# A change to a kernel

A Trainium2 kernel in raw Bass. Each change is traced through the code before it is run; then its result is given, and at the end why.

## The inputs

From the reference program:

~~~python
D_MODEL = 1024
BATCH = 1
SEQ = 512
DEPTH = 2
N_A_LAYERS = DEPTH // 2
N_B_LAYERS = DEPTH - N_A_LAYERS
SSM_EXPAND = 2
D_INNER = SSM_EXPAND * D_MODEL
SSM_HEAD_DIM = 64
SSM_HEADS = D_INNER // SSM_HEAD_DIM
SSM_GROUPS = 4
SSM_STATE = 128
CONV_WIDTH = 4
CHUNK = 256
CONV_DIM = D_INNER + 2 * SSM_GROUPS * SSM_STATE
SSM_IN_DIM = D_INNER + CONV_DIM + SSM_HEADS
MLA_HEADS = 16
QK_NOPE = 64
QK_ROPE = 32
V_HEAD = 64
Q_LORA = 384
KV_LORA = 256
ROPE_BASE = 10000.0
Q_BLOCK = 128
MLA_IN_DIM = Q_LORA + MLA_HEADS * V_HEAD
EPS = 1e-6
DEPTH_2 = 1
CHUNK_2 = 128
A_WIDTH = D_MODEL
A_HEADS = 8
A_HEAD_DIM = A_WIDTH // A_HEADS
B_WIDTH = D_MODEL
B_GROUPS = 16
B_GROUP_DIM = B_WIDTH // B_GROUPS
CONV_WIDTH_2 = 3
D_FF = ((8 * D_MODEL // 3 + 127) // 128) * 128
N_IN = 2 * A_WIDTH + 3 * B_WIDTH + 2 * D_MODEL
_drawn_inputs = setup_inputs
def setup_inputs(seed=0):
    out = dict(first_inputs(seed))
    for name, value in second_inputs(seed + 1).items():
        if name != "x":
            out[name + "_2"] = value
    return out
def setup_inputs(seed=0):
    import zlib
    import numpy as np
    out = dict(_drawn_inputs(seed))
    spreads = {}
    factors = {'g_pre': 3.906,
     'ssm_conv_b': 4.161,
     'ssm_g_out': 6.064,
     'kv_g_in': 8.0,
     'kv_g_latent': 8.0,
     'mla_g_q': 8.0,
     'g_final': 82.313,
     'sgu_norm_2': 100.375,
     'sgu_b_2': 92.041,
     'ffn2_norm_2': 20.116,
     'ssm_D': 2.926,
     'ffn1_norm_2': 8.0,
     'mix_norm_2': 3.879,
     'conv_w_2': 3.138,
     'w_proj_b_2': 3.172}
    for name, (base, spread) in spreads.items():
        noise = np.random.default_rng([zlib.crc32(name.encode()), seed]).standard_normal(out[name].shape)
        drawn = base * np.exp(spread * noise) if base else spread * noise
        out[name] = __import__('jax').numpy.asarray(drawn.astype(out[name].dtype))
    for name, factor in factors.items():
        out[name] = (out[name] * factor).astype(out[name].dtype)
    return out
~~~

## The kernel

This version passes the check below. Parts that the changes do not touch are left out, as marked.

~~~python
from collections import defaultdict
from contextlib import ExitStack
import numpy as np
import concourse.bass as bass
from concourse import mybir
F32 = mybir.dt.float32
F32R = mybir.dt.float32r
BF16 = mybir.dt.bfloat16
I32 = mybir.dt.int32
ACT = mybir.ActivationFunctionType
ALU = mybir.AluOpType
AX = mybir.AxisListType
D = 1024
S = 512
KT = D // 128
EPS = 1e-6
FT = 22
NR = 4
NS = 3
AHEAD = NS - 1
N_CONST = 16
BIG = -3.0e38
SCALE = 96 ** -0.5
MAGIC = 12582912.0
PI = float(np.float32(np.pi)) - 2e-7
OFF = [0, 512, 896, 1152]
POFF = [0, 128, 384, 768]
TOFF = [0, 512, 1024, 896]
READY = [3, 1]
MLA_ORDER = [3, 4, 5, 6, 0, 1, 2, 7, 8, 9, 10]
VECS = [("g_pre0", 8), ("g_pre1", 8), ("conv_w", 96), ("conv_b", 24), ("ssm_D", 16), ("g_out", 16),
        ("kv_g_in", 8), ("kv_g_latent", 2), ("g_q", 3), ("g_final", 8), ("ffn1_norm", 8), ("mix_norm", 8),
        ("sgu_norm", 8), ("conv_w2", 24), ("ffn2_norm", 8), ("final_norm", 8), ("dt_bias", 1), ("A_log", 1),
        ("inv", 1), ("sign", 1)]
def vec_columns():
    at, out = 0, {}
    for name, n in VECS:
        out[name] = (at, n)
        at += n
    return out, at
def conv_units(g):
    return [32 + g, 36 + g] + [16 + 4 * g + j for j in range(4)]
def pair_units():
    z, out = 0, []
    for g in range(4):
        rest = conv_units(g + 1) if g < 3 else []
        for j in range(4):
            mine = []
            for i in range(2):
                if rest and not (i == 1 and j % 2 == 1):
                    mine.append(rest.pop(0))
                else:
                    mine.append(z)
                    z += 1
            out.append(mine)
    return out
def unit_order():
    seq = [("ssm_in", 40)]
    seq += [("ssm_in", n) for n in conv_units(0)]
    for units in pair_units():
        seq += [("ssm_in", n) for n in units]
    seq += [("ssm_in", 14), ("ssm_in", 15)]
    seq += [("ssm_out_a", k) for k in range(8)]
    seq += [("ssm_out_b", n) for n in range(8)]
    seq += [("kv_down", k) for k in range(4)]
    seq += [("mla_in", n) for n in MLA_ORDER]
    seq += [("ukv_v", n) for n in range(2)]
    for g in range(4):
        seq += [("qa", g), ("qb", g)]
    seq += [("mla_out", n) for n in range(8)]
    for f in ("ffn1", "ffn2"):
        for j in range(FT):
            seq += [(f + "_in", j), (f + "_in", FT + j)]
        seq += [(f + "_out", 3 * c + n) for c in range(8) for n in range(3)]
        if f == "ffn1":
            seq += [("mix_v", n) for n in range(8)]
            seq += [("mix_in", n) for n in range(8)]
            for j in range(8):
                seq += [("mix_in", 16 + j), ("mix_in", 24 + j), ("mix_in", 8 + j)]
            for j in range(8):
                seq += [("mix_in", 32 + j), ("proj_a", j), ("mix_in", 40 + j), ("proj_b", j)]
            seq += [("mix_out", n) for n in range(8)]
    return seq
def head_steps():
    out = [[("q", 0, 0), ("k", 0, 0), ("q", 0, 1)], [("q", 0, 2), ("k", 0, 1)]]
    for g in (1, 2, 3):
        out += [[("q", g, 0), ("k", g, 0)], [("q", g, 1)], [("q", g, 2)], [("k", g, 1)]]
    return out + [[], [], []]
def ssm_steps():
    steps, due, gates, no = [], [], [], 0
    def tile(n):
        nonlocal no
        no += 1
        now = [x for x in due if x[0] <= no]
        side = []
        for x in now:
            due.remove(x)
            side.append(x[1])
            if x[1][0] == "gsum":
                due.append((no + 3, ("gscale", x[1][1])))
        mine = gates[:]
        del gates[:]
        steps.append(("tile", n, mine, side))
        for what, m in mine:
            if what == "zgate" and m % 4 == 3:
                due.append((no + 1, ("gfold", m // 4)))
# ... lines 107 to 120 left out
    def unit(n):
        tile(n)
        if n < 16:
            steps.append(("zed", n))
            gates.append(("zgate", n))
        else:
            conv(n)
# ... lines 128 to 142 left out
    for q, (one, two) in enumerate(pair_units()):
# ... lines 144 to 158 left out
def turn_pieces():
    rest, out = 2 * np.pi, []
    for _ in range(4):
        e = np.floor(np.log2(rest))
        c = np.floor(rest / 2.0 ** (e - 7)) * 2.0 ** (e - 7)
        out.append(float(c))
        rest -= c
    return out + [float(np.float32(rest))]
class Sem:
    def __init__(self, handle):
        self.h = handle
        self.n = 0
    def next(self):
        self.n += 1
        return self.h, self.n
class Chain:
    def __init__(self, handle):
        self.h = handle
        self.n = 0
    def up(self):
        self.n += 1
        return self.h
class Waits:
    def __init__(self, engine):
        self.engine = engine
        self.met = {}
    def wait_ge(self, sem, value):
        if self.met.get(sem.name, 0) < value:
            self.met[sem.name] = value
            self.engine.wait_ge(sem, value)
class Banks:
    def __init__(self):
        self.bank, self.full, self.empty, self.before, self.top = {}, {}, {}, {}, {}
    def place(self, key, bank, full, empty):
        self.bank[key], self.full[key], self.empty[key] = bank, full, empty
        self.before[key] = self.top.get(bank)
        self.top[bank] = key
class Ring:
    def __init__(self, ids):
        self.ids, self.at = ids, 0
    def next(self):
        b = self.ids[self.at % len(self.ids)]
        self.at += 1
        return b
class Squares:
    def __init__(self):
        self.slot, self.square, self.folded, self.gone = {}, {}, {}, {}
        self.n, self.turn, self.last = 0, 0, [None, None]
    def add(self, key):
        self.n += 1
        self.square[key] = self.n
        if key[1]:
            i = self.turn % 2
            self.turn += 1
            self.slot[key] = i
            self.gone[key] = self.last[i]
            self.last[i] = key
    def fold(self, key):
        self.folded[key] = len(self.folded) + 1
def build(nc, dr, out):
    with ExitStack() as top:
        build_in(nc, dr, out, top)
def build_in(nc, dr, out, top):
    def sem(name):
        return top.enter_context(nc.semaphore(name))
    def sb(name, shape, dt=F32, stack=top):
        return stack.enter_context(nc.sbuf_tensor(name, shape, dt))
    raw = [sb(f"raw{i}", [128, 1024]) for i in range(NR)]
    wr = [sb(f"wr{i}", [128, 1024], F32R) for i in range(NS)]
    wl = [sb(f"wl{i}", [128, 1024], F32R) for i in range(NS)]
    XR = sb("XR", [128, KT, S], F32R)
    XL = sb("XL", [128, KT, S], F32R)
    H = sb("H", [128, KT, S])
    SQ = [sb(f"SQ{i}", [128, S]) for i in range(2)]
    ACC = sb("ACC", [128, S])
    TB = sb("TB", [128, S])
    RS = sb("RS", [128, S])
    cols, nv = vec_columns()
    vec = sb("vec", [128, nv])
    ident = sb("ident", [128, 128])
    ones = sb("ones", [128, 128])
    identb = sb("identb", [128, 128], BF16)
    mneg = sb("mneg", [128, 128], BF16)
    SV, SS, RN, RQ, RT, RP, GV, GW, GN = [sb(n, [128, 4]) for n in ("SV", "SS", "RN", "RQ", "RT", "RP", "GV", "GW",
                                                                     "GN")]
    gain2 = sb("gain2", [128, KT])
    PB = [top.enter_context(nc.psum_tensor(f"pb{i}", [128, S], F32)) for i in range(8)]
    ph = ExitStack()
    YN = sb("YN", [128, 16, S], F32, ph)
    SZ = [sb(f"SZ{i}", [128, S], F32, ph) for i in range(2)]
    ph2 = ExitStack()
    tri = sb("tri", [128, S], F32, ph2)
    pick = sb("pick", [64, 32], F32R, ph2)
    before = sb("before", [128, 128], F32, ph2)
    U = [sb(f"U{i}", [128, S + 3], F32, ph2) for i in range(2)]
    CV = [sb(f"CV{i}", [128, S], F32, ph2) for i in range(2)]
    XD = sb("XD", [128, 4, 4, 128], F32, ph2)
    BC = sb("BC", [128, 2, S], F32, ph2)
    CB = [sb(f"CB{i}", [128, 1280], F32, ph2) for i in range(2)]
    LL = [sb(f"LL{i}", [128, 2, 1664], F32, ph2) for i in range(2)]
    CH = sb("CH", [64, S], F32R, ph2)
    HQ = sb("HQ", [128, 128], F32R, ph2)
    DT, T1, T2, T3, CM = [sb(n, [128, 128], F32, ph2) for n in ("DT", "T1", "T2", "T3", "CM")]
    DTT = sb("DTT", [128, 4, 32], F32, ph2)
    NCT = sb("NCT", [128, 4, 32], F32, ph2)
    CMT = sb("CMT", [128, 4, 32], F32, ph2)
    negA = sb("negA", [128, 1], F32, ph2)
    prior = sb("prior", [128, 1], F32, ph2)
    ph2.close()
    YR = sb("YR", [128, 16, S], F32R, ph2)
    YL = sb("YL", [128, 16, S], F32R, ph2)
    ph2.close()
    ph.close()
    CQ = sb("CQ", [128, 2, 3, S], F32R, ph)
    CK = sb("CK", [128, 2, 2, S], F32R, ph)
    SG = sb("SG", [128, 8, S], F32, ph)
    VT = sb("VT", [128, 4, 1024], F32, ph)
    QT = [sb(f"QT{i}", [128, S], F32, ph) for i in range(5)]
    KH = [sb(f"KH{i}", [128, S], F32, ph) for i in range(4)]
    PP = [sb(f"PP{i}", [128, 1280], F32, ph) for i in range(3)]
    PT = [sb(f"PT{i}", [128, 1280], F32, ph) for i in range(2)]
    TQ = sb("TQ", [128, S], F32, ph)
    RK = sb("RK", [128, S], F32, ph)
    TA = sb("TA", [128, S], F32, ph)
    TS = sb("TS", [128, S], F32, ph)
    OT = sb("OT", [128, S], F32, ph)
    st4 = [sb(f"st4{i}", [128, 4, 4], F32, ph) for i in range(3)]
    craw = [PP[0][:, 0:512], PP[0][:, 512:1024], PP[1][:, 0:512], PP[1][:, 512:1024], PP[2][:, 0:512]]
    ph.close()
    HRS, HLS, GAS, UPS = [], [], [], []
    ph = ExitStack()
    HRS.append(sb("ffn1HR", [128, FT, S], F32R, ph))
    HLS.append(sb("ffn1HL", [128, FT, S], F32R, ph))
    GAS.append([sb(f"ffn1GA{i}", [128, S], F32, ph) for i in range(2)])
    UPS.append([sb(f"ffn1UP{i}", [128, S], F32, ph) for i in range(2)])
    ph.close()
    YA = sb("YA", [128, 2, 8, S], F32R, ph)
    VG = sb("VG", [128, 4, 1024], F32, ph2)
    UG = sb("UG", [128, 8, S], F32, ph2)
    BB = sb("BB", [128, 1024], F32, ph2)
    WS = sb("WS", [128, 8, 128], F32, ph2)
    G1 = [sb(f"G1{i}", [128, S], F32, ph2) for i in range(3)]
    vs = sb("vs", [128, 4, 2], F32, ph2)
    vr = sb("vr", [128, 4], F32, ph2)
    ph2.close()
    YB = sb("YB", [128, 2, 8, S], F32R, ph)
    MG = sb("MG", [128, 2, 8, S], F32R, ph)
    C1 = TB
    TP = [sb(f"TP{i}", [128, S + 2], F32, ph) for i in range(2)]
    CW = [sb("CW", [128, S], F32, ph), ACC]
    ph.close()
    HRS.append(sb("ffn2HR", [128, FT, S], F32R, ph))
    HLS.append(sb("ffn2HL", [128, FT, S], F32R, ph))
    GAS.append([sb(f"ffn2GA{i}", [128, S], F32, ph) for i in range(2)])
    UPS.append([sb(f"ffn2UP{i}", [128, S], F32, ph) for i in range(2)])
    ph.close()
    X, Kk, C = [SZ[1][:, 128 * i:128 * i + 128] for i in range(3)]
    def col(name, i=0):
        at = cols[name][0] + i
        return vec[:, at:at + 1]
    s_raw = [sem(f"s_raw{i}") for i in range(NR)]
    s_x = [sem(f"s_x{i}") for i in range(KT)]
    s_vec, s_pos, s_bias, s_ws, s_out = sem("s_vec"), sem("s_pos"), sem("s_bias"), sem("s_ws"), sem("s_out")
    s_hi, s_lo, s_unit = sem("s_hi"), sem("s_lo"), sem("s_unit")
    s_xhi, s_xlo = sem("s_xhi"), sem("s_xlo")
    s_res = sem("s_res")
    s_sq, s_fold, s_sums, s_sv = sem("s_sq"), sem("s_fold"), sem("s_sums"), sem("s_sv")
    s_groot, s_root, s_spread, s_rs, s_vroot = [sem("s_" + n) for n in ("groot", "root", "spread", "rs", "vroot")]
    s_const, s_warm = sem("s_const"), sem("s_warm")
    a_step, v_step, g_step = Chain(sem("s_act_step")), Chain(sem("s_dve_step")), Chain(sem("s_pool_step"))
    s_dtev, s_dtabs, s_dtexp, s_dtrec, s_dtrelu, s_dt = [sem("s_dt" + n) for n in ("ev", "abs", "exp", "rec", "relu", "")]
    s_nega, s_cum, s_prior, s_pv = sem("s_nega"), sem("s_cum"), sem("s_prior"), sem("s_pv")
    s_cm, s_hq, s_chh, s_chl = sem("s_cm"), sem("s_hq"), sem("s_chh"), sem("s_chl")
    s_flip, s_nct = sem("s_flip"), sem("s_nct")
    s_u, s_conv, s_silu = sem("s_u"), sem("s_conv"), sem("s_silu")
    s_mix, s_cb, s_tok, s_xd = sem("s_mix"), sem("s_cb"), sem("s_tok"), sem("s_xd")
    s_dec, s_ll, s_mul, s_y, s_yn = sem("s_dec"), sem("s_ll"), sem("s_mul"), sem("s_y"), sem("s_yn")
    s_zed, s_zsilu, s_zg, s_ynorm = sem("s_zed"), sem("s_zsilu"), sem("s_zg"), sem("s_ynorm")
    s_yhi, s_ylo = sem("s_yhi"), sem("s_ylo")
    s_rotarg, s_sin, s_rot = sem("s_rotarg"), sem("s_sin"), sem("s_rot")
    s_craw, s_kr, s_krope, s_ckhi, s_cklo = [sem("s_" + n) for n in ("craw", "kr", "krope", "ckhi", "cklo")]
    s_cqhi, s_cqlo = sem("s_cqhi"), sem("s_cqlo")
    s_rk, s_tq, s_sg, s_sgs, s_v, s_vt = sem("s_rk"), sem("s_tq"), sem("s_sg"), sem("s_sgs"), sem("s_v"), sem("s_vt")
    s_qp, s_qe, s_qt, s_kh = sem("s_qp"), sem("s_qe"), sem("s_qt"), sem("s_kh")
    s_sc, s_low, s_exp, s_tot = sem("s_sc"), sem("s_low"), sem("s_exp"), sem("s_tot")
    s_pwd, s_pwa, s_turn, s_pt = sem("s_pwd"), sem("s_pwa"), sem("s_turn"), sem("s_pt")
# ... lines 345 to 365 left out
    def whole(name, n):
        return s_unit, unit[name, n] + 1
    def tile_x(stage, t):
        return 8 * stage + t + 1
# ... lines 370 to 380 left out
    def sq_gone(key):
        return s_fold, sq.folded[key]
# ... lines 383 to 447 left out
    def place_project(h):
        for kind, g, i in pieces[h + 1]:
            if kind == "q":
                bk.place(("q", g, i), ring.next(), (s_qp, 3 * g + i + 1), (s_qe, 2 * g + i + 1) if i < 2 else
                         (s_qt, 4 * g + 4))
            else:
                bk.place(("k", g, i), ring.next(), whole(("qa", "qb")[i], g), (s_kh, 4 * g + 2 * i + 2))
# ... lines 455 to 519 left out
    def ffn_turn(f, j):
        return () if j < READY[f] else range(j + 1) if j == READY[f] else (j,)
    def queries(h):
        return QT[h % 4 if h % 4 < 3 else 3 + h // 4 % 2]
    def width(j):
        return dr[seq[j][0]][seq[j][1]].shape[1]
# ... lines 526 to 545 left out
            e.dma_start(out[n], H[:, n, :]).then_inc(s_out, 16)
        w.wait_ge(s_out, 16 * KT)
    @block.tensor
    def _(e):
        w = Waits(e)
        n_unit = [0]
        def take(name, n):
            j = unit[name, n]
            assert j == n_unit[0]
            n_unit[0] += 1
            w.wait_ge(s_lo, j + 1)
            return wr[j % NS], wl[j % NS]
        def opened(key):
            old = bk.before[key]
            if old is not None:
                w.wait_ge(*bk.empty[old])
            return PB[bk.bank[key]]
        def three(o, r, l, xr, xl, first, last):
            e.matmul(o, r, xr, start=first, stop=False)
            e.matmul(o, r, xl, start=False, stop=False)
            return e.matmul(o, l, xr, start=False, stop=last)
        def sums(key, at=0, bank=None):
            b = "sum " + (key if bank is None else bank)
            o = opened(b) if at == 0 else PB[bk.bank[b]]
            w.wait_ge(s_fold, sq.folded[key, sizes[key] - 1])
            for i in range(4):
                m = e.matmul(o[:, at + i:at + i + 1], accs[key][:, 128 * i:128 * i + 128], ones[:, 0:1], start=True,
                             stop=True)
            m.then_inc(s_sums, 1)
        def spread(key):
            o = opened("spread " + key)
            w.wait_ge(*rooted[key])
            r4 = root_of.get(key, RN)
            for i in range(4):
                m = e.transpose(o[:, 128 * i:128 * i + 128], r4[:, i:i + 1].to_broadcast([128, 128]), ident[:, :])
            m.then_inc(s_spread, 1)
        def tile_of(key, name, n, xr, xl, k=KT, ready=None, side=None):
            o = opened(key)
            r, l = take(name, n)
            for t in range(k):
                if t == k - 1 and side is not None:
                    side()
                if ready is not None:
                    w.wait_ge(ready[0], ready[1] + t + 1)
                c = slice(128 * t, 128 * t + 128)
                m = three(o[:, :], r[:, c], l[:, c], xr[:, t, :], xl[:, t, :], t == 0, t == k - 1)
            m.then_inc(s_unit, 1)
        def ssm_side(what, *m):
            if what == "xsum":
                sums("x")
            elif what == "xscale":
                spread("x")
            elif what == "prior":
                o = opened("prior")
                w.wait_ge(s_cum, 1)
                e.matmul(o[:, 0:1], before[:, :], CM[:, 127:128], start=True, stop=True).then_inc(s_prior, 1)
            elif what == "flip":
                o = opened("flip")
                w.wait_ge(s_dt, 1)
                w.wait_ge(s_cm, 1)
                e.transpose(o[:, 0:128], DT[:, :], ident[:, :])
                e.transpose(o[:, 128:256], CM[:, :], ident[:, :]).then_inc(s_flip, 1)
            elif what == "mix":
                g, k = m
                n = S - 128 * k
                o = opened(("mix", g, k))
                w.wait_ge(s_silu, max(conv_no[32 + g], conv_no[36 + g]) + 1)
                e.matmul(o[:, 0:n], BC[:, 0, 128 * k:128 * k + 128], BC[:, 1, 128 * k:S], start=True,
                         stop=True).then_inc(s_mix, 1)
            elif what == "tok":
                t = m[0]
                o = opened(("tok", t))
                w.wait_ge(s_silu, conv_no[16 + t] + 1)
                for i in range(4):
                    f = e.transpose(o[:, 128 * i:128 * i + 128], YN[:, t, 128 * i:128 * i + 128], ident[:, :])
                f.then_inc(s_tok, 1)
            elif what == "gsum":
                sums(f"g{m[0]}")
            elif what == "gscale":
                spread(f"g{m[0]}")
        def decays(q):
            w.wait_ge(s_chh, 1)
            w.wait_ge(s_chl, 1)
            for h in (2 * q, 2 * q + 1):
                o = opened(("decay", h))
                e.matmul(o[:, :], pick[:, h:h + 1].to_broadcast([64, 128]), CH[:, :], start=True,
                         stop=True).then_inc(s_dec, 1)
        def heads(q):
            j = q % 4
            y = opened(("y", q))
            w.wait_ge(s_mul, q + 1)
            w.wait_ge(s_xd, q + 1)
            for k in range(4):
                for p in range(2):
                    m = e.matmul(y[64 * p:64 * p + 64, 128 * k:S], XD[:, k, j, 64 * p:64 * p + 64],
                                 LL[q % 2][:, p, 512 * k:512 * k + S - 128 * k], start=k == 0, stop=k == 3)
            m.then_inc(s_y, 1)
        def first_mixer():
            for what, n, *more in steps:
                if what == "tile":
                    tile_of(("p", n), "ssm_in", n, XR, XL, ready=(s_xlo, 0) if n == 40 else None,
                            side=lambda: [ssm_side(*x) for x in more[1]])
                elif what == "decay":
                    decays(n)
                elif what == "y":
                    heads(n)
            for k in range(8):
                r, l = take("ssm_out_a", k)
                for t in (2 * k, 2 * k + 1):
                    w.wait_ge(s_ylo, t + 1)
                    for n in range(4):
                        o = opened(("oa", n)) if t == 0 else PB[4 + n]
                        c = slice(512 * (t % 2) + 128 * n, 512 * (t % 2) + 128 * n + 128)
                        m = three(o[:, :], r[:, c], l[:, c], YR[:, t, :], YL[:, t, :], t == 0, t == 15)
                    if t % 2 == 1:
                        m.then_inc(s_unit, 1)
                    for x in tail.get(t, ()):
                        ssm_side(*x)
            for n in range(4):
                o = opened(("ob", n))
                for u in range(2):
                    r, l = take("ssm_out_b", 2 * n + u)
                    for t in range(8):
                        c = slice(128 * t, 128 * t + 128)
                        m = three(o[:, :], r[:, c], l[:, c], YR[:, 8 * u + t, :], YL[:, 8 * u + t, :], u + t == 0,
                                  u == 1 and t == 7)
                    m.then_inc(s_unit, 1)
        def latents():
            for k in range(4):
                r, l = take("kv_down", k)
                for t in (2 * k, 2 * k + 1):
                    w.wait_ge(s_xlo, tile_x(1, t))
                    for n in range(3):
                        o = opened(("kd", n)) if t == 0 else PB[n]
                        if t == 7 and n == 2:
                            sums("kv")
                        c = slice(384 * (t % 2) + 128 * n, 384 * (t % 2) + 128 * n + 128)
                        m = three(o[:, :], r[:, c], l[:, c], XR[:, t, :], XL[:, t, :], t == 0, t == 7)
                m.then_inc(s_unit, 1)
            def side(i):
                if i == 0:
                    spread("kv")
                if i == 2:
                    sums("ck")
                if i == 4:
                    spread("ck")
                if i == 8:
                    sums("cq")
                if i == 10:
                    spread("cq")
            for i, n in enumerate(MLA_ORDER):
                tile_of(("mi", n), "mla_in", n, XR, XL, ready=(s_xlo, 16), side=lambda: side(i))
            w.wait_ge(s_cklo, 2)
            for hf in range(2):
                for i in range(4):
                    o = opened(("v", hf, i))
                    if i == 0:
                        r, l = take("ukv_v", hf)
                    tk = slice(128 * i, 128 * i + 128)
                    for t in range(2):
                        c = slice(512 * t, 512 * t + 512)
                        e.matmul(o[:, :], CK[:, 0, t, tk], r[:, c], start=t == 0, stop=False)
                        e.matmul(o[:, :], CK[:, 0, t, tk], l[:, c], start=False, stop=False)
                        m = e.matmul(o[:, :], CK[:, 1, t, tk], r[:, c], start=False, stop=t == 1)
                    m.then_inc(s_v if i < 3 else s_unit, 1)
        half = [None, None]
        def project(h):
            for kind, g, i in pieces[h + 1]:
                if kind == "q":
                    if i < 2:
                        half[:] = take(("qa", "qb")[i], g)
# ... lines 717 to 731 left out
        def scores(h):
            q, kh = queries(h), KH[h % 4]
            w.wait_ge(s_qt, h + 1)
            w.wait_ge(s_kh, h + 1)
            for i, key, at in ((3, 3, 0), (2, 2, 0), (0, 2, 384), (1, 1, 0)):
                o = opened(("sc", h, key)) if at == 0 else PB[3]
                n = 128 * (i + 1)
                e.matmul(o[:, at:at + n], q[:, 128 * i:128 * i + 128], kh[:, 0:n], start=True, stop=False)
                e.matmul(o[:, at + n - 128:at + n], identb[:, :], mneg[:, :], start=False, stop=True).then_inc(s_sc, 1)
        def turn(o, h, k, at):
            for i in range(k, 4):
                m = e.transpose(o[:, at + 128 * (i - k):at + 128 * (i - k) + 128],
                                PP[h % 3][:, POFF[i] + 128 * k:POFF[i] + 128 * k + 128], ident[:, :])
            return m
        def turn_most(h):
            w.wait_ge(s_pwd, h + 1)
            w.wait_ge(s_pwa, h + 1)
            turn(opened(("pt", h, 0)), h, 0, 0).then_inc(s_turn, 1)
            o = opened(("pt", h, 1))
            turn(o, h, 1, 0)
            turn(o, h, 3, 384).then_inc(s_turn, 1)
        def turn_rest(h):
            turn(opened(("pt", h, 2)), h, 2, 0).then_inc(s_turn, 1)
        def values(j):
            o = opened(("o", j))
            for k, piece in ((0, 1), (1, 2), (3, 2), (2, 3)):
                n = S - 128 * k
                for p in range(2):
                    h = 2 * j + p
                    w.wait_ge(s_pt, 3 * h + piece)
                    m = e.matmul(o[64 * p:64 * p + 64, 128 * k:S], VT[:, k, 64 * h:64 * h + 64],
                                 PT[p][:, TOFF[k]:TOFF[k] + n], start=k == 0, stop=k == 2)
            m.then_inc(s_val, 1)
# ... lines 765 to 791 left out
            def side(j):
                if f == 0 and j == 1:
                    sums("m1", 0, "m")
                    sums("m2", 4, "m")
                if f == 0 and j == READY[0]:
                    spread("both")
                if f == 0 and j == READY[0] + 2:
                    spread("first")
                if f == 1 and j == 0:
                    sums("f2")
                if f == 1 and j == READY[1]:
                    spread("f2")
# ... lines 804 to 816 left out
        def second_mixer():
# ... lines 818 to 834 left out
            def mix_tokens(j):
                o = opened(("mt", j))
                w.wait_ge(s_vgn, 1)
                w.wait_ge(s_ws, 16)
                for c in range(4):
                    m = e.matmul(o[:, 128 * c:128 * c + 128], VG[:, c, 128 * j:128 * j + 128], WS[:, j, :], start=True,
                                 stop=True)
                m.then_inc(s_mt, 1)
            for j in range(10):
# ... lines 844 to 858 left out
            for n in range(8):
                tile_of(("mx", n), "mix_out", n, MG[:, 0], MG[:, 1], ready=(s_mglo, 0))
        w.wait_ge(s_const, N_CONST)
        first_mixer()
        latents()
# ... lines 864 to 870 left out
    def _(e):
# ... lines 872 to 874 left out
        def hi():
            j = n_hi[0]
            n_hi[0] += 1
            if j >= len(seq) or seq[j][0] in ("qa", "qb"):
                return
            w.wait_ge(s_hi, j)
            w.wait_ge(s_raw[j % NR], 16 * (j // NR + 1))
            if j >= NS:
                w.wait_ge(s_unit, j - NS + 1)
            e.activation(wr[j % NS][:, 0:width(j)], raw[j % NR][:, 0:width(j)], ACT.Copy).then_inc(s_hi, 1)
        def square(key, src, gain=1.0):
            i = sq.slot.get(key)
            if i is None:
                e.activation(accs[key[0]][:, :], src, ACT.Square, scale=gain).then_inc(s_sq, 1)
                return
            if sq.gone[key] is not None:
                w.wait_ge(*sq_gone(sq.gone[key]))
            e.activation(SQ[i][:, :], src, ACT.Square, scale=gain).then_inc(s_sq, 1)
        def x_hi(t, src, gain):
            if gain is None:
                e.activation(XR[:, t, :], src, ACT.Copy).then_inc(s_xhi, 1)
            else:
                e.activation(XR[:, t, :], src, ACT.Copy, scale=gain).then_inc(s_xhi, 1)
# ... lines 898 to 910 left out
        def side(what, *m):
            if what == "prior":
                w.wait_ge(s_cm, 1)
                e.activation(HQ[:, :], CM[:, :], ACT.Copy).then_inc(s_hq, 1)
                w.wait_ge(s_hq, 1)
                for q in range(4):
                    o = e.activation(CH[0:32, 128 * q:128 * q + 128], HQ[32 * q:32 * q + 32, :].bitcast(F32), ACT.Copy)
                o.then_inc(s_chh, 1)
        def decays(q):
# ... lines 920 to 937 left out
        def y_hi(t):
            w.wait_ge(s_ynorm, t + 1)
            e.activation(YR[:, t, :], YN[:, t, :], ACT.Copy).then_inc(s_yhi, 1)
        def after_residual(stage, n, session, st, gain):
            w.wait_ge(s_res, 8 * stage + n + 1)
            square((session, n), H[:, n, :])
            if gain is not None:
                x_hi(n, H[:, n, :], col(gain, n))
# ... lines 946 to 1020 left out
        def turned(h, piece, b, c0, c1):
            w.wait_ge(s_turn, 3 * h + piece)
            if h >= 2:
                w.wait_ge(s_val, h // 2)
            e.activation(PT[h % 2][:, c0:c1], PB[b][:, 0:c1 - c0], ACT.Copy).then_inc(s_pt, 1)
# ... lines 1026 to 1141 left out
    def _(e):
# ... lines 1143 to 1160 left out
        def fold(*key):
            w.wait_ge(s_sq, sq.square[key])
            acc = accs[key[0]]
            if key[1] > 1:
                w.wait_ge(s_fold, sq.folded[key[0], key[1] - 1])
            i = sq.slot[key]
            e.tensor_tensor(acc[:, :], acc[:, :], SQ[i][:, :], ALU.add).then_inc(s_fold, 1)
        def x_lo(st, t, src, gain):
            w.wait_ge(s_xhi, tile_x(st, t))
            r = XR[:, t, :].bitcast(F32)
            if gain is None:
                e.tensor_tensor(XL[:, t, :], src, r, ALU.subtract).then_inc(s_xlo, 1)
            else:
                e.scalar_tensor_tensor(out=XL[:, t, :], in0=src, scalar=gain, in1=r, op0=ALU.mult,
                                       op1=ALU.subtract).then_inc(s_xlo, 1)
        def then(sem_, last):
            return sem_ if last else c.up()
# ... lines 1178 to 1191 left out
        def root(key, n=D):
            w.wait_ge(*bk.full["sum " + key])
            e.tensor_scalar(SV[:, :], PB[3][:, 0:4], 1.0 / n, EPS, ALU.mult, ALU.add).then_inc(s_sv, 1)
            w.wait_ge(s_sv, taken[key])
            newton(RN, s_root)
        def row_scale(key):
            b = bk.bank["spread " + key]
            w.wait_ge(*bk.full["spread " + key])
            e.tensor_copy(RS[:, :], PB[b][:, :]).then_inc(s_rs, 1)
        def sum_of(key, n):
            w.wait_ge(*bk.full["sum " + key])
            if key != "g0":
                w.wait_ge(s_groot, rooted[key][1] - 1)
            e.tensor_scalar(GV[:, :], PB[bk.bank["sum " + key]][:, 0:4], 1.0 / n, EPS, ALU.mult, ALU.add).then_inc(s_sv, 1)
# ... lines 1206 to 1236 left out
        def side(what, *m):
# ... lines 1238 to 1241 left out
            elif what == "prior":
# ... lines 1243 to 1249 left out
                for q in range(4):
                    o = e.tensor_copy(CH[32:64, 128 * q:128 * q + 128], T1[32 * q:32 * q + 32, :])
                o.then_inc(s_chl, 1)
            elif what == "flip":
# ... lines 1254 to 1265 left out
            elif what == "tok":
# ... lines 1267 to 1272 left out
                e.tensor_tensor(XD[:, :, j, :].rearrange("p s (a d) -> p s a d", a=2),
                                PB[bk.bank["tok", t]][:, :].rearrange("p (s a d) -> p s a d", s=4, a=2),
                                DTT[:, :, h:h + 2].unsqueeze(3).to_broadcast([128, 4, 2, 64]), ALU.mult).then_inc(s_xd, 1)
            elif what == "gfold":
                fold(f"g{m[0]}", 3)
# ... lines 1278 to 1299 left out
        def y_lo(t):
            w.wait_ge(s_yhi, t + 1)
            e.tensor_tensor(YL[:, t, :], YN[:, t, :], YR[:, t, :].bitcast(F32), ALU.subtract).then_inc(s_ylo, 1)
        def residual(stage, n, key, half=False):
            w.wait_ge(*bk.full[key])
            o = PB[bk.bank[key]]
            if half:
                e.scalar_tensor_tensor(out=H[:, n, :], in0=o[:, :], scalar=0.5, in1=H[:, n, :], op0=ALU.mult,
                                       op1=ALU.add).then_inc(s_res, 1)
            else:
                e.tensor_tensor(H[:, n, :], H[:, n, :], o[:, :], ALU.add).then_inc(s_res, 1)
        def after_residual(n, session, st, gain):
            if n >= 2:
                fold(session, n - 1)
            if gain is not None:
                x_lo(st, n, H[:, n, :], col(gain, n))
# ... lines 1316 to 1349 left out
        def first_mixer():
            for what, n, *more in steps:
# ... lines 1352 to 1369 left out
                elif what == "mul":
# ... lines 1371 to 1373 left out
                    for k in range(4):
                        d = S - 128 * k
                        x = LL[n % 2][:, :, 512 * k:512 * k + d]
                        m = e.tensor_tensor(x, x, CB[g % 2][:, OFF[k]:OFF[k] + d].unsqueeze(1).to_broadcast([128, 2, d]),
                                            ALU.mult)
                    m.then_inc(s_mul, 1)
# ... lines 1380 to 1583 left out
        def ffn(f, gain):
# ... lines 1585 to 1603 left out
            for n in range(KT):
                for _ in range(3):
                    lo()
                w.wait_ge(s_hn, 8)
                residual(2 * f + 2, n, (name, 2, n), half=True)
                after_residual(n, ("mx", "fin")[f], 5, gain)
        def second_mixer():
# ... lines 1611 to 1629 left out
            for j in range(10):
                if j < 8:
                    lo()
                if j >= 2:
# ... lines 1634 to 1638 left out
                    e.scalar_tensor_tensor(out=g1[:, :].rearrange("p (c q) -> p c q", c=4),
                                           in0=o[:, :].rearrange("p (c q) -> p c q", c=4), scalar=col("sgu_norm", k),
                                           in1=BB[:, 128 * k:128 * k + 128].unsqueeze(1).to_broadcast([128, 4, 128]),
                                           op0=ALU.mult, op1=ALU.add).then_inc(s_g1, 1)
                    w.wait_ge(s_g1, k + 1)
# ... lines 1644 to 1654 left out
            m.then_inc(c.up(), 1)
            w.wait_ge(c.h, c.n)
            for j in range(8):
                i = j % 2
                mid, cw = TP[i][:, 1:S + 1], CW[i][:, :]
                lo()
                w.wait_ge(*bk.full["c1", j])
                e.tensor_tensor(C1[:, :], PB[bk.bank["c1", j]][:, :], RS[:, :], ALU.mult).then_inc(s_c1, 1)
                lo()
                w.wait_ge(s_c1, j + 1)
                w.wait_ge(*bk.full["mid", j])
                e.tensor_tensor(mid, PB[bk.bank["mid", j]][:, :], C1[:, :], ALU.mult).then_inc(s_mid, 1)
                w.wait_ge(s_mid, j + 1)
                e.tensor_tensor(mid, mid, RS[:, :], ALU.mult).then_inc(c.up(), 1)
                w.wait_ge(c.h, c.n)
                e.tensor_scalar(cw, TP[i][:, 0:S], col("conv_w2", 3 * j), None, ALU.mult).then_inc(c.up(), 1)
                for k in (1, 2):
                    w.wait_ge(c.h, c.n)
                    e.scalar_tensor_tensor(out=cw, in0=TP[i][:, k:k + S], scalar=col("conv_w2", 3 * j + k), in1=cw,
                                           op0=ALU.mult, op1=ALU.add).then_inc(c.up(), 1)
                lo()
                w.wait_ge(c.h, c.n)
                e.tensor_tensor(cw, cw, RS[:, :], ALU.mult).then_inc(c.up(), 1)
                w.wait_ge(c.h, c.n)
                w.wait_ge(*bk.full["cw", j])
                e.tensor_tensor(cw, cw, PB[bk.bank["cw", j]][:, :], ALU.mult).then_inc(s_cwx, 1)
                w.wait_ge(s_ybhi, j + 1)
                e.tensor_tensor(YB[:, 1, j, :], cw, YB[:, 0, j, :].bitcast(F32), ALU.subtract).then_inc(s_yblo, 1)
            for j in range(8):
                for p in range(2):
                    x = (CW if p == 0 else TP)[j % 2][:, 0:S]
                    i = 2 * j + p + 1
                    lo()
                    w.wait_ge(*bk.full["e", j, p])
                    e.tensor_tensor(x, PB[bk.bank["e", j, p]][:, :], RS[:, :], ALU.mult).then_inc(s_e, 1)
                    lo()
                    w.wait_ge(*bk.full["proj", j, p])
                    w.wait_ge(s_es, i)
                    e.tensor_tensor(x, x, PB[bk.bank["proj", j, p]][:, :], ALU.mult).then_inc(s_proj, 1)
                m = CW[j % 2][:, :]
                w.wait_ge(s_proj, 2 * j + 2)
                e.tensor_tensor(m, m, TP[j % 2][:, 0:S], ALU.add).then_inc(s_mg, 1)
                w.wait_ge(s_mghi, j + 1)
                e.tensor_tensor(MG[:, 1, j, :], m, MG[:, 0, j, :].bitcast(F32), ALU.subtract).then_inc(s_mglo, 1)
            for n in range(8):
                lo()
                residual(3, n, ("mx", n))
                after_residual(n, "f2", 6, "ffn2_norm")
        e.memset(RQ[:, :], 0.0).then_inc(s_warm, 1)
        lo()
        w.wait_ge(s_vec, 16)
        w.wait_ge(s_const, N_CONST)
        for i in range(2):
            e.memset(U[i][:, 0:3], 0.0).then_inc(c.up(), 1)
        for t in range(KT):
            x_lo(0, t, H[:, t, :], col("g_pre0", t))
        lo()
        lo()
        for t in range(1, KT):
            fold("x", t)
        w.wait_ge(a_step.h, 1)
        e.tensor_scalar(negA[:, :], negA[:, :], -1.0, None, ALU.mult).then_inc(c.up(), 1)
        first_mixer()
        latents()
        attention()
        ffn(0, "mix_norm")
        second_mixer()
        ffn(1, None)
        fold("fin", 7)
        root("fin")
        w.wait_ge(*bk.full["spread fin"])
        for n in range(KT):
            e.scalar_tensor_tensor(out=H[:, n, :], in0=H[:, n, :], scalar=col("final_norm", n), in1=PB[3][:, :],
                                   op0=ALU.mult, op1=ALU.mult).then_inc(s_fin, 1)
    @block.gpsimd
    def _(e):
        w = Waits(e)
        c = g_step
        e.memset(ident[:, :], 0.0).then_inc(s_const, 1)
        e.memset(ones[:, :], 1.0).then_inc(s_const, 1)
        e.memset(tri[:, :], 1.0).then_inc(s_const, 1)
        e.memset(identb[:, :], 0.0).then_inc(s_const, 1)
        e.memset(before[:, :], 0.0).then_inc(s_const, 1)
        e.memset(mneg[:, :], 0.0).then_inc(s_const, 1)
        e.memset(pick[:, :].bitcast(F32), 0.0).then_inc(s_const, 1)
        w.wait_ge(s_const, 7)
        e.affine_select(out=ident[:, :], in_=ident[:, :], compare_op=ALU.not_equal, fill=1.0, base=0,
                        pattern=[[-1, 128]], channel_multiplier=1).then_inc(s_const, 1)
        e.affine_select(out=identb[:, :], in_=identb[:, :], compare_op=ALU.not_equal, fill=1.0, base=0,
                        pattern=[[-1, 128]], channel_multiplier=1).then_inc(s_const, 1)
        e.affine_select(out=tri[:, :], in_=tri[:, :], compare_op=ALU.is_ge, fill=0.0, base=0, pattern=[[1, S]],
                        channel_multiplier=-1).then_inc(s_const, 1)
        for i, d in enumerate((32, 64, 96)):
            if i:
                w.wait_ge(s_const, 10 + i)
            e.affine_select(out=before[:, :], in_=before[:, :], compare_op=ALU.not_equal, fill=1.0, base=-d,
                            pattern=[[1, 128]], channel_multiplier=-1).then_inc(s_const, 1)
        e.affine_select(out=mneg[:, :], in_=mneg[:, :], compare_op=ALU.is_ge, fill=BIG, base=0, pattern=[[-1, 128]],
                        channel_multiplier=1).then_inc(s_const, 1)
        e.affine_select(out=pick[:, :], in_=pick[:, :].bitcast(F32), compare_op=ALU.not_equal, fill=1.0, base=0,
                        pattern=[[-1, 32]], channel_multiplier=1).then_inc(s_const, 1)
        w.wait_ge(s_const, 15)
        e.affine_select(out=pick[:, :], in_=pick[:, :].bitcast(F32), compare_op=ALU.not_equal, fill=1.0, base=-32,
                        pattern=[[-1, 32]], channel_multiplier=1).then_inc(s_const, 1)
        def mul(o, a, b):
            w.wait_ge(c.h, c.n)
            e.tensor_tensor(o[:, :], a[:, :], b[:, :], ALU.mult).then_inc(c.up(), 1)
        w.wait_ge(s_dtrec, 1)
        e.tensor_tensor(T1[:, :], T1[:, :], T3[:, :], ALU.mult).then_inc(c.up(), 1)
        mul(T2, T1, T1)
        w.wait_ge(c.h, c.n)
        e.tensor_scalar(T3[:, :], T2[:, :], 1.0 / 13, None, ALU.mult).then_inc(c.up(), 1)
        for k in range(5, 0, -1):
            w.wait_ge(c.h, c.n)
            e.tensor_scalar(T3[:, :], T3[:, :], 1.0 / (2 * k + 1), None, ALU.add).then_inc(c.up(), 1)
            mul(T3, T3, T2)
        w.wait_ge(c.h, c.n)
        e.tensor_scalar(T3[:, :], T3[:, :], 1.0, 2.0, ALU.add, ALU.mult).then_inc(c.up(), 1)
        mul(T3, T3, T1)
        w.wait_ge(s_dtrelu, 1)
        w.wait_ge(c.h, c.n)
        e.tensor_tensor(DT[:, :], T3[:, :], DT[:, :], ALU.add).then_inc(s_dt, 1)
        for key, dst in (("g0", GN), ("g1", GN), ("g2", GN), ("g3", GN), ("ck", RT), ("cq", GN)):
            w.wait_ge(s_sv, taken[key])
            if key in ("g1", "g2", "g3"):
                w.wait_ge(s_spread, spreads[key])
            e.tensor_scalar(dst[:, :].bitcast(I32), GV[:, :].bitcast(I32), -0.5, float(0x5F3759DF), ALU.mult,
                            ALU.add).then_inc(c.up(), 1)
            for i in range(3):
                w.wait_ge(c.h, c.n)
                e.tensor_tensor(GW[:, :], dst[:, :], dst[:, :], ALU.mult).then_inc(c.up(), 1)
                mul(GW, GW, GV)
                w.wait_ge(c.h, c.n)
                e.tensor_scalar(GW[:, :], GW[:, :], -0.5, 1.5, ALU.mult, ALU.add).then_inc(c.up(), 1)
                w.wait_ge(c.h, c.n)
                e.tensor_tensor(dst[:, :], dst[:, :], GW[:, :], ALU.mult).then_inc(s_groot if i == 2 else c.up(), 1)
        for j in range(unit["qa", 0], unit["qb", 3] + 1):
            w.wait_ge(s_lo, j)
            w.wait_ge(s_hi, j + 1)
            e.tensor_tensor(wl[j % NS][:, 0:width(j)], raw[j % NR][:, 0:width(j)],
                            wr[j % NS][:, 0:width(j)].bitcast(F32), ALU.subtract).then_inc(s_lo, 1)
def lhs_tiles(w, cols):
    k = w.shape[0] // 128
    w = w[:, cols].reshape(k, 128, -1, 128)
    return np.ascontiguousarray(w.transpose(2, 1, 0, 3)).reshape(w.shape[2], 128, k * 128)
def rows_of(w, width):
    k = w.shape[0] // 256
    w = w.reshape(k, 2, 128, w.shape[1] // width, width)
    return np.ascontiguousarray(w.transpose(3, 0, 2, 1, 4)).reshape(-1, 128, 2 * width)
def lay_out(inputs):
    z = {n: np.asarray(a) for n, a in inputs.items()}
    f = {}
    w = z["ssm_w_in"][0]
    dtc = np.tile(np.arange(5120, 5152), 4)
    f["ssm_in"] = lhs_tiles(w, np.concatenate([np.arange(5120), dtc]))
    w = z["ssm_w_out"][0]
    f["ssm_out_a"] = rows_of(w[:, 0:512], 512)
    f["ssm_out_b"] = np.ascontiguousarray(
        lhs_tiles(w, np.arange(512, 1024)).reshape(4, 128, 2, 1024).transpose(0, 2, 1, 3)).reshape(8, 128, 1024)
    rope = np.arange(256, 288)
    swap = np.concatenate([np.arange(272, 288), np.arange(256, 272)])
    f["kv_down"] = rows_of(z["kv_w_down"][:, np.concatenate([np.arange(256), rope, rope, rope, swap])], 384)
    f["mla_in"] = lhs_tiles(z["mla_w_in"][0], np.arange(1408))
    up = z["kv_w_up"].reshape(256, 16, 128)
    f["ukv_v"] = rows_of(np.ascontiguousarray(up[:, :, 64:]).reshape(256, 1024), 512)
    base = np.arange(16)[:, None] * 96
    at = []
    for g in range(4):
        last = base[4 * g + 3] + np.arange(96)
        for i in range(3):
            at += [base[4 * g + i] + np.arange(96), last[32 * i:32 * i + 32]]
    q = lhs_tiles(z["mla_w_uq"][0], np.concatenate(at)).reshape(4, 3, 128, 384)
    k = lhs_tiles(np.ascontiguousarray(up[:, :, 0:64]).reshape(256, 1024), np.arange(1024)).reshape(4, 2, 128, 256)
    f["qa"] = np.concatenate([q[:, 0], k[:, 0]], 2)
    f["qb"] = np.concatenate([q[:, 1], q[:, 2], k[:, 1]], 2)
    f["mla_out"] = lhs_tiles(z["mla_w_out"][0], np.arange(1024))
    for n in ("ffn1", "ffn2"):
        f[n + "_in"] = lhs_tiles(z[n + "_w_in_2"][0], np.arange(44 * 128))
        f[n + "_out"] = lhs_tiles(z[n + "_w_out_2"][0], np.arange(1024))
    w = z["w_in_2"][0]
    f["mix_v"] = rows_of(w[:, 1024:2048], 512)
    f["mix_in"] = lhs_tiles(w, np.concatenate([np.arange(1024), np.arange(2048, 7168)]))
    f["proj_a"] = lhs_tiles(z["w_proj_a_2"][0], np.arange(1024))
    f["proj_b"] = lhs_tiles(z["w_proj_b_2"][0], np.arange(1024))
    f["mix_out"] = lhs_tiles(z["w_out_2"][0], np.arange(1024))
    f["x"] = np.ascontiguousarray(z["x"][0].T).reshape(8, 128, 512)
    f["positions"] = np.repeat(np.ascontiguousarray(z["positions"]).reshape(4, 128), 32, axis=0)
    f["sgu_b"] = np.ascontiguousarray(z["sgu_b_2"][0].reshape(1, 1024))
    f["sgu_w"] = np.ascontiguousarray(z["sgu_w_2"][0].transpose(2, 0, 1))
    def fold(a):
        return a.reshape(-1, 128).T
    freq = np.arange(16, dtype=np.float32) * np.float32(2)
    inv = np.tile(np.float32(10000.0) ** (-freq / np.float32(32)), 8)
    sign = np.tile(np.repeat(np.float32([-1.0, 1.0]), 16), 4)
    parts = {
# ... lines 1850 to 1857 left out
        "dt_bias": np.tile(z["ssm_dt_bias"][0], 4)[:, None], "A_log": np.tile(z["ssm_A_log"][0], 4)[:, None],
# ... lines 1859 to 1862 left out
def program(nc, f):
    dr = {}
    for n, a in f.items():
        dt = I32 if n == "positions" else F32
        dr[n] = nc.dram_tensor("in_" + n, a.shape, dt, kind="ExternalInput").ap()
    out = nc.dram_tensor("out_0", (8, 128, 512), F32, kind="ExternalOutput").ap()
    for n in ("ffn1_out", "ffn2_out"):
        dr[n] = Units(dr[n])
    dr["sgu_b"] = dr["sgu_b"].to_broadcast([128, 1024])
    build(nc, dr, out)
class Units:
    def __init__(self, ap):
        self.ap = ap
    def __getitem__(self, n):
        return self.ap[n // 3][:, 1024 * (n % 3):min(1024 * (n % 3) + 1024, 2816)]
def kernel(**inputs):
    import concourse.bacc as _bacc
    from concourse.bass_utils import run_bass_kernel_spmd as _run
    f = lay_out(inputs)
    nc = _bacc.Bacc("TRN2", target_bir_lowering=False, num_devices=1)
    program(nc, f)
    r = _run(nc, [{"in_" + n: a for n, a in f.items()}], core_ids=[0])
    got = r.results[0]["out_0"]
    return np.ascontiguousarray(got.reshape(1024, 512).T).reshape(1, 512, 1024)
~~~

## The check

Each version is built for the chip and then run in the instruction-level simulator with its race detector on. The run must end, and the outputs must be finite and agree with the reference within bounds. A version can fail by a data race, a semaphore race, a deadlock, NaN or inf, wrong values, a read of memory that it has not written, or a refusal by the build. The simulator fills memory that was never written with NaN and refuses most reads of bytes that still belong to an earlier tile. The race detector takes semaphore waits and drains, with what follows from them, as order. Queue order serves between TensorE's matmuls and transposes, except in the row-tile case below; on another engine it does not order a compute instruction's write after an earlier compute instruction's read, whatever the distance. It also counts as data races, when nothing orders them, two engines on one PSUM bank and 32-partition quadrant, reads included; two matmuls from different row tiles of one tiling mode into one bank and quadrant; and two Pool instructions in which different Q7 cores both read or both write the same 16 partitions, the cores being counted from each operand's start partition. A wait on an engine's compute instruction covers its earlier compute instructions. Most reads of SBUF or PSUM bytes last written under another tensor's name are refused, padding included.

## Change 1, to the kernel above

~~~diff
--- before.py
+++ after.py
@@ -18,7 +18,7 @@
 NR = 4
 NS = 3
 AHEAD = NS - 1
-N_CONST = 16
+N_CONST = 17
 BIG = -3.0e38
 SCALE = 96 ** -0.5
 MAGIC = 12582912.0
@@ -248,7 +248,7 @@
     SZ = [sb(f"SZ{i}", [128, S], F32, ph) for i in range(2)]
     ph2 = ExitStack()
     tri = sb("tri", [128, S], F32, ph2)
-    pick = sb("pick", [64, 32], F32R, ph2)
+    pick = sb("pick", [128, 32], F32R, ph2)
     before = sb("before", [128, 128], F32, ph2)
     U = [sb(f"U{i}", [128, S + 3], F32, ph2) for i in range(2)]
     CV = [sb(f"CV{i}", [128, S], F32, ph2) for i in range(2)]
@@ -256,7 +256,7 @@
     BC = sb("BC", [128, 2, S], F32, ph2)
     CB = [sb(f"CB{i}", [128, 1280], F32, ph2) for i in range(2)]
     LL = [sb(f"LL{i}", [128, 2, 1664], F32, ph2) for i in range(2)]
-    CH = sb("CH", [64, S], F32R, ph2)
+    CH = sb("CH", [128, S], F32R, ph2)
     HQ = sb("HQ", [128, 128], F32R, ph2)
     DT, T1, T2, T3, CM = [sb(n, [128, 128], F32, ph2) for n in ("DT", "T1", "T2", "T3", "CM")]
     DTT = sb("DTT", [128, 4, 32], F32, ph2)
@@ -628,7 +628,7 @@
             w.wait_ge(s_chl, 1)
             for h in (2 * q, 2 * q + 1):
                 o = opened(("decay", h))
-                e.matmul(o[:, :], pick[:, h:h + 1].to_broadcast([64, 128]), CH[:, :], start=True,
+                e.matmul(o[:, :], pick[:, h:h + 1].to_broadcast([128, 128]), CH[:, :], start=True,
                          stop=True).then_inc(s_dec, 1)
         def heads(q):
             j = q % 4
@@ -1737,7 +1737,8 @@
         e.memset(before[:, :], 0.0).then_inc(s_const, 1)
         e.memset(mneg[:, :], 0.0).then_inc(s_const, 1)
         e.memset(pick[:, :].bitcast(F32), 0.0).then_inc(s_const, 1)
-        w.wait_ge(s_const, 7)
+        e.memset(CH[64:128, :].bitcast(F32), 0.0).then_inc(s_const, 1)
+        w.wait_ge(s_const, 8)
         e.affine_select(out=ident[:, :], in_=ident[:, :], compare_op=ALU.not_equal, fill=1.0, base=0,
                         pattern=[[-1, 128]], channel_multiplier=1).then_inc(s_const, 1)
         e.affine_select(out=identb[:, :], in_=identb[:, :], compare_op=ALU.not_equal, fill=1.0, base=0,
@@ -1746,14 +1747,14 @@
                         channel_multiplier=-1).then_inc(s_const, 1)
         for i, d in enumerate((32, 64, 96)):
             if i:
-                w.wait_ge(s_const, 10 + i)
+                w.wait_ge(s_const, 11 + i)
             e.affine_select(out=before[:, :], in_=before[:, :], compare_op=ALU.not_equal, fill=1.0, base=-d,
                             pattern=[[1, 128]], channel_multiplier=-1).then_inc(s_const, 1)
         e.affine_select(out=mneg[:, :], in_=mneg[:, :], compare_op=ALU.is_ge, fill=BIG, base=0, pattern=[[-1, 128]],
                         channel_multiplier=1).then_inc(s_const, 1)
         e.affine_select(out=pick[:, :], in_=pick[:, :].bitcast(F32), compare_op=ALU.not_equal, fill=1.0, base=0,
                         pattern=[[-1, 32]], channel_multiplier=1).then_inc(s_const, 1)
-        w.wait_ge(s_const, 15)
+        w.wait_ge(s_const, 16)
         e.affine_select(out=pick[:, :], in_=pick[:, :].bitcast(F32), compare_op=ALU.not_equal, fill=1.0, base=-32,
                         pattern=[[-1, 32]], channel_multiplier=1).then_inc(s_const, 1)
         def mul(o, a, b):
~~~

### Trace

1. The hunks, in order.
- `N_CONST` goes from 16 to 17; TensorE and VectorE wait on `s_const` for it.
- `pick` grows from [64, 32] to [128, 32], F32R, in `ph2`.
- `CH` grows from [64, S] to [128, S], F32R, in `ph2`.
- The matmul in `decays` takes `pick[:, h:h + 1].to_broadcast([128, 128])` and `CH[:, :]`: contraction over 128 partitions instead of 64, same banks `("decay", h)`, same `s_dec`.
- GpSimd gains `e.memset(CH[64:128, :].bitcast(F32), 0.0).then_inc(s_const, 1)`; the following wait goes from 7 to 8.
- The loop wait goes from `10 + i` to `11 + i`.
- The wait before the last select on `pick` goes from 15 to 16.

2. Counting `s_const`. Memsets: `ident` 1, `ones` 2, `tri` 3, `identb` 4, `before` 5, `mneg` 6, `pick` 7, `CH` 8. The wait for 8 needs all eight, since no select is issued before it. Selects: `ident` 9, `identb` 10, `tri` 11. Loop trip i = 0 has no wait and gives 12. Trip i = 1 waits for 12, gives 13. Trip i = 2 waits for 13, gives 14. `mneg` 15, first `pick` select 16, wait for 16, second `pick` select 17. Can any wait be met by a different set of increments? Each value equals the number of increments issued ahead of it on the queue, so each needs all of them. `N_CONST = 17` equals the total, so no deadlock arises in the printed waits.

3. Other users of `s_const`. TensorE has `w.wait_ge(s_const, N_CONST)` before `first_mixer()`, VectorE has the same line before its `U` memsets. ScalarE's opening lines, and any literal wait on `s_const` in softplus or side, are left out.

4. Values of `pick` on 128 partitions. The memset `pick[:, :]` now zeroes all 128. The first select has base 0, `channel_multiplier=1`, pattern step -1 over 32 columns: the expression is p - c, and the fill 1.0 lands where it equals 0, so p = c, partitions 0 to 31. The second has base -32: p - 32 - c = 0, partitions 32 to 63. Could a partition from 64 up receive a 1? There p - c is at least 64 - 31 = 33 and p - 32 - c at least 1, neither zero, so those partitions keep 0.0.

5. Who writes `CH` before the first read. ScalarE writes `CH[0:32, 128 * q:128 * q + 128]` for q = 0 to 3, columns 0 to 511, then `s_chh`. VectorE writes `CH[32:64, ...]` likewise, then `s_chl`. The new memset covers partitions 64 to 127, all 512 columns, under the name `CH`. Together: 128 partitions by 512 columns, no gap, no overlap. `decays` waits `s_chh` 1 and `s_chl` 1; the memset is covered by TensorE's wait for 17, which includes increment 8. Without the memset the matmul would read memory that nothing has written; with it the extra terms are 0 times 0.

6. The product. For q = 0, h = 0: out[m, n] = CH[0, n] + CH[32, n] + 126 zero terms. For q = 7, h = 15: CH[15, n] + CH[47, n]. For q = 15, h = 31: CH[31, n] + CH[63, n]; column 31 is the last of `pick`. The values equal the former ones. Output is 128 partitions by 512 fp32 columns, one bank, with `start=True, stop=True`.

7. Row tiles. The old matmul used 64 array rows; the new one uses all 128, as the neighbouring `three`, `heads` and `mix` matmuls do. Both operands start at partition 0 and span 128. No second row tile writes the same bank, and `opened(("decay", h))` still waits on the bank's previous reader.

8. Neighbours of the new memset on GpSimd. The check counts two Pool instructions in which different Q7 cores both read or both write the same 16 partitions, cores counted from the operand's start partition. `CH[64:128, :]` starts at 64, so core 0 handles partitions 64 to 79 up to core 3 on 112 to 127. The preceding `pick` memset puts cores 4 to 7 on those partition numbers, but on another tensor's bytes: `pick` holds 128 bytes per partition, `CH` a separate 2048. Does any other printed Pool instruction touch `CH`? The block uses `ident`, `ones`, `tri`, `identb`, `before`, `mneg`, `pick`, `T1`, `T2`, `T3`, `DT`, `GV`, `GW`, `GN`, `RT`, `raw`, `wr`, `wl`; besides the new memset none is `CH`. After the memset comes `w.wait_ge(s_const, 8)`, so everything later on the queue is ordered. If the rule were counted on partitions regardless of bytes, the unwaited pair `pick` memset and `CH` memset would be flagged; a data race as defined needs the same memory, which this pair lacks. A small doubt stays here.

9. Earlier or later owners of those bytes. `CH` belongs to `ph2`, the first phase, so nothing lived at its address earlier. After `ph2.close()`, `YL` reuses the range. `y_hi` waits `s_ynorm`, which follows the mixer's TensorE results, all issued after TensorE's wait for 17, and `y_lo`, which writes `YL`, waits `s_yhi`, so the memset precedes them by transitivity. The lines that raise `s_ynorm` are left out.

10. Space. An SBUF allocation reserves its bytes on all 128 partitions whatever its partition count, so `pick` stays 128 bytes and `CH` 2048 bytes per partition. No address moves.

11. Legality of the operands. Start partition 64 with 64 partitions is a quadrant boundary, SBUF only, 4-byte dtype. The open question is float32r: `pick` is last written by `affine_select(out=pick[:, :], ...)` as F32R, and `CH[0:64]` by copies whose output is F32R, but `CH[64:128]` is written only through `.bitcast(F32)` and then feeds a float32r matmul. Would the build refuse a float32r operand produced by an F32-view memset? The Trainium skill does not say. The value 0.0 has the same bits in either reading, so the numbers are unaffected; no printed line shows a refusal. The stationary broadcast keeps step 0 in the free dimension and changes only its partition count, 128, the array's height.

12. Weighing. Counts close at 8, 12, 13, 16 and 17; every byte of `CH` and `pick` is written under its own name; the sums are unchanged. The riskiest new access is the matmul's read of `CH[64:128, :]`, closed by the new memset together with TensorE's `w.wait_ge(s_const, N_CONST)`. The doubts that remain are a build check on the F32-view write into a float32r operand (met first, if it exists) and the Pool core rule at start partition 64. Neither follows from the printed lines, so the version is expected to pass.

Verdict before the run: it passes the check (chance of passing: 80 in 100).

### Result

The version failed with a data race.

~~~text
RaceCondition: Serialization hazard (Pool instruction with Q7 core 4 writing SBUF partitions 64-79 then Pool instruction with Q7 core 0 writing SBUF partitions 64-79): the earlier instruction is Pool instruction #11 and engine Pool is only synchronized with Pool instructions through #4 when the current instruction issues; two Q7 cores both reading, or both writing, the same 16 SBUF partitions at the same time can corrupt data and hang the Pool engine (seen on trn2 hardware). Make the Pool engine wait for the earlier instruction's completion before it issues the current one.
Earlier instruction:
I-15469 :  PL Memset out=[dt.float32@pick_set:[[32, 128], [1, 32]]] mode=Const constant=0  update:S[s_const]++1
Current instruction:
I-15470 :  PL Memset out=[dt.float32@CH_set+32768:[[512, 64], [1, 512]]] mode=Const constant=0  update:S[s_const]++1
~~~

## Trying a fix

The message names two Pool memsets: earlier #11 on `pick`, current on `CH`. `pick[:, :]` starts at partition 0, so its core 4 writes partitions 64-79; `CH[64:128, :]` starts at 64, so its core 0 writes the same 64-79. Nothing waits between them: Pool is synchronized only through #4, and `w.wait_ge(s_const, 8)` stands after both. Separate tensors do not help, since the rule counts partitions, so step 8's dismissal fails. The added `CH` memset set this off. The six memsets before `pick` also span all 128 partitions and are equally unwaited. A repair can make Pool see all seven complete before the `CH` memset: a wait for 7 does so, because exactly seven increments precede it. The wait for 8 already guards the selects that follow.

~~~diff
--- before.py
+++ after.py
@@ -1738,4 +1738,5 @@
         e.memset(mneg[:, :], 0.0).then_inc(s_const, 1)
         e.memset(pick[:, :].bitcast(F32), 0.0).then_inc(s_const, 1)
+        w.wait_ge(s_const, 7)
         e.memset(CH[64:128, :].bitcast(F32), 0.0).then_inc(s_const, 1)
         w.wait_ge(s_const, 8)
~~~

The wait for 7 needs every earlier memset, so no core of them is still writing when the shifted cores of the `CH` memset start; the wait for 8 closes the other side. No count changes: the totals stay 8, 16 and 17, and no deadlock arises. The run reached Pool memsets, so the build accepted the operands. What remains is a left-out literal wait on `s_const`, or a later order on the bytes of `CH`; both seem unlikely. Chance of passing: 88 in 100.

The patched version passed the check.

The run confirms that the wait for 7 closes the hazard and that the check finds no second fault behind it; the patched version was not run on a chip. The patch cures the fault and keeps the whole change, the larger matmul included. It gives up the overlap of the `CH` memset with the seven memsets ahead of it. No run tested the enlarged `pick` and `CH` apart from the rest.

## Why change 1 failed

The deciding rule comes from the check: two Pool instructions in which different Q7 cores both write the same 16 partitions must be ordered, and the bytes need not overlap. The original memsets were also unwaited, but all start at partition 0, so each group of partitions kept one core.

The Trainium skill's "GPSIMD Engine Reference" agrees that consecutive Pool instructions are no barrier between cores. Harm is as the message reports; not run on a chip.

The trace in hindsight. Step 8 found the pair and the cores, then dismissed it: "a data race as defined needs the same memory, which this pair lacks." It assumed that the Pool rule compares bytes. The check's wording speaks only of "the same 16 partitions", with no mention of tensors or addresses, and lists it as a case counted in addition. The step's own mapping of cores already met that wording. Step 12 then wrote of this doubt that it did not follow "from the printed lines", which was false, and named the matmul's read as riskiest.

The counts 8, 12, 13, 16 and 17 hold. Step 11's doubt about the F32-view write was no fault: the build accepted it, and the patched version keeps it.

To carry over. When a new GpSimd instruction has an operand starting at a partition other than its unwaited neighbours' start, map cores to 16-partition groups from each start partition; if two different cores both write, or both read, one group, a wait or an explicit drain is needed, or a start partition that keeps each group on one core, even when the tensors differ.
